# A change to a kernel

A Trainium2 kernel in Tile. Each change is traced through the code before it is run; then its result is given, and at the end why.

## The inputs

From the reference program:

~~~python
D_MODEL = 1024
BATCH = 1
SEQ = 512
DEPTH = 2
A_HEADS = 4
A_KDIM = 128
A_VDIM = 128
A_CHUNK = 64
B_GROUPS = 4
B_GDIM = 128
B_CHUNK = 128
C_QHEADS = 8
C_KVHEADS = 2
C_HDIM = 64
C_WINDOW = 128
C_BLOCK = 128
ROPE_THETA = 500000.0
ROPE_DIM = C_HDIM // 4
N_BRANCH = 3
D_FF = 4 * D_MODEL
EPS = 1e-6
A_KW = A_HEADS * A_KDIM
A_VW = A_HEADS * A_VDIM
B_W = B_GROUPS * B_GDIM
C_QW = C_QHEADS * C_HDIM
C_KVW = C_KVHEADS * C_HDIM
BRANCH_W = A_VW
SPLIT_SIZES = (A_KW, A_VW, A_KW, A_KW, A_VW, B_W, B_W, C_QW, C_KVW, C_KVW, N_BRANCH * D_MODEL)
D_IN = sum(SPLIT_SIZES)
kernel_name = 'hybrid_hgrn2_gmlp_swa_encoder'
_drawn_inputs = setup_inputs
def setup_inputs(seed: int = 0) -> dict:
    key = jax.random.key(seed)
    ks = jax.random.split(key, 14)
    f32 = jnp.float32
    def nrm(k, shape, scale):
        return jax.random.normal(k, shape, f32) * scale
    return {
        'x': nrm(ks[0], (BATCH, SEQ, D_MODEL), 1.0),
        'w_in': nrm(ks[1], (DEPTH, D_MODEL, D_IN), D_MODEL ** -0.5),
        'ln1': 1.0 + nrm(ks[2], (DEPTH, D_MODEL), 0.02),
        'lb_logits': nrm(ks[3], (DEPTH, 2, A_KW), 0.5),
        'a_norm': 1.0 + nrm(ks[4], (DEPTH, A_VDIM), 0.02),
        'w_s': nrm(ks[5], (DEPTH, B_GROUPS, B_CHUNK, B_CHUNK), B_CHUNK ** -0.5),
        'b_s': 1.0 + nrm(ks[6], (DEPTH, B_GROUPS, B_CHUNK), 0.1),
        'sink': nrm(ks[7], (DEPTH, C_QHEADS), 0.5),
        'w_br': nrm(ks[8], (DEPTH, N_BRANCH, BRANCH_W, D_MODEL), BRANCH_W ** -0.5),
        'w_out': nrm(ks[9], (DEPTH, D_MODEL, D_MODEL), D_MODEL ** -0.5),
        'ln2': 1.0 + nrm(ks[10], (DEPTH, D_MODEL), 0.02),
        'w_up': nrm(ks[11], (DEPTH, D_MODEL, D_FF), D_MODEL ** -0.5),
        'w_down': nrm(ks[12], (DEPTH, D_FF, D_MODEL), D_FF ** -0.5),
        'final_norm': 1.0 + nrm(ks[13], (D_MODEL,), 0.02),
    }
def setup_inputs(seed=0):
    import zlib
    import numpy as np
    out = dict(_drawn_inputs(seed))
    spreads = {}
    factors = {}
    for name, (base, spread) in spreads.items():
        noise = np.random.default_rng([zlib.crc32(name.encode()), seed]).standard_normal(out[name].shape)
        drawn = base * np.exp(spread * noise) if base else spread * noise
        out[name] = jnp.asarray(drawn.astype(out[name].dtype))
    for name, factor in factors.items():
        out[name] = (out[name] * factor).astype(out[name].dtype)
    return out
~~~

## The kernel

This version passes the check below. Parts that the changes do not touch are left out, as marked.

~~~python
import contextlib
import math
import numpy as np
import concourse.bass as bass
from concourse import mybir
F32 = mybir.dt.float32
F32R = mybir.dt.float32r
U8 = mybir.dt.uint8
AF = mybir.ActivationFunctionType
ALU = mybir.AluOpType
P = 128
S = 512
D = 1024
KT = D // P
# ... lines 15 to 17 left out
CW = 1024
# ... lines 19 to 22 left out
A_Q, A_I, A_FF, A_FB, A_G, B_U, B_V = [i * 512 for i in range(7)]
C_Q, C_K, C_V, G_Z = 3584, 4096, 4224, 4352
def ap_of(t, off, dims):
    return bass.AP(tensor=t.tensor, offset=t.offset + off, ap=[t.ap[0]] + dims)
def pairs(t, off=0):
    return ap_of(t, off, [[1, S // 2], [S // 2, 2]])
def by_two(pt):
    return pt.rearrange("p (a b) -> p a b", b=2)
def natural(t):
    return t.rearrange("p (a b) -> p a b", a=2)
def sorted_(pt):
    return ap_of(pt, 0, [[1, 2], [2, S // 2]])
def _chunk_keys():
    res = []
# ... lines 37 to 48 stand in the diff
        for qd in range(4):
            res += [(l, "up", qd, q, i) for q in range(4) for i in range(2)]
# ... lines 51 to 57 stand in the diff
    ctr = [0]
    pools = []
    def pool(**kw):
        p = tc.tile_pool(**kw)
        pools.append(p)
        return p.__enter__()
    cst = pool(name="cst", bufs=1)
    sb = pool(name="sb", bufs=1)
    pad = pool(name="pad", bufs=1)
    ps = pool(name="ps", bufs=4, space=bass.MemoryType.PSUM)
    dram = pool(name="dram", bufs=1, space=bass.MemoryType.DRAM)
    SLOTS = {"x": 16, "l": 8, "l2": 4, "tv": 8, "rb": 1, "jk": 1,
# ... lines 70 to 76 stand in the diff
    BANKS = {"m": 2, "a": 2, "c": 2, "s": 2}
    GROUPS = (("m", "m", "c", "c"), ("a", "a", "s", "s"))
    WR, WB, NZ, NCT, NSM = 3, 3, 3, 4, 3
    WQ = {"t3": 4, "b21": 2, "b22": 2}
    def nm(s):
        ctr[0] += 1
        return f"{s}_{ctr[0]}"
    def T(tag, name, dt=F32):
        where = part[HOME[tag]] if tag in HOME else sb
        return where.tile([P, S], dt, tag=tag, bufs=SLOTS[tag], name=nm(name))
# ... lines 87 to 106 left out
    def PT(tag, name):
        return ps.tile([P, S], F32, tag="p_" + tag, bufs=BANKS[tag], name=nm(name))
    boost = [False]
    def hp():
        return tc.high_priority() if boost[0] else contextlib.nullcontext()
    class later:
        def __init__(self, n):
            self.n = n
        def __enter__(self):
            tc.cur_priority += self.n
        def __exit__(self, *e):
            tc.cur_priority -= self.n
# ... lines 119 to 123 left out
    with hp():
# ... lines 125 to 128 left out
    wp = PT("s", "warm")
    for _ in range(10):
        nc.tensor.matmul(wp.rearrange("p (a b) -> p a b", a=4), warm, ap_of(warm, 0, [[0, 4], [1, P]]), start=True, stop=True)
# ... lines 132 to 148 left out
    def wload(*key):
        if key in ready:
            return ready.pop(key)
        with hp():
            raw = sb.tile([P, CW], F32, tag="wr", bufs=WR, name=nm("wr"))
            with tc.issue_after(last_u[0].ins) if key[:3] == (0, "f", 1) else contextlib.nullcontext():
                last_w[0] = nc.sync.dma_start(raw, ws[CHUNK[key]])
            return wsplit(raw, CHUNK[key] if key[1:] in SUMMED else None)
    def W(tag):
        return part["wt" if tag == "t3" else "wq"].tile([P, CW], F32, tag=tag, bufs=WQ[tag], name=nm(tag))
    class Unit:
        def __init__(self, *key, behind=None):
            self.key, self.t, self.behind = key, {}, behind
        def chunk(self, q, i):
            return ws[CHUNK[self.key + (q, i)]]
        def load(self, what):
            q = {"b11": 0, "t3": 1, "b22": 2, "b21": 3}[what]
            tag = what if what != "b11" else "t3" if self.key[1] == "un" else "wr"
            ts = self.t[what] = []
            for i in range(2):
                t = W(tag) if tag != "wr" else sb.tile([P, CW], F32, tag="wr", bufs=WR, name=nm("wr"))
                with hp(), tc.issue_after(self.behind[0].ins) if self.behind and what == "t3" else contextlib.nullcontext():
                    d = nc.sync.dma_start(t, self.chunk(q, i))
                    if self.key == (0, "un", 0):
                        last_u[0] = d
                ts.append(t)
            if what == "t3":
                self.add("t3", 2)
        def add(self, what, q):
            with hp():
                for i in range(2):
                    with tc.issue_after(self.behind[0].ins) if self.behind else contextlib.nullcontext():
                        nc.gpsimd.dma_start(self.t[what][i], self.chunk(q, i), accum_op=ALU.add)
    def whl():
        return (sb.tile([P, CW], F32R, tag="wh", bufs=WB, name=nm("wh")),
                sb.tile([P, CW], F32R, tag="wl", bufs=WB, name=nm("wl")))
    cast_i, sub_i, halves_i, third = [None], [None], [None], [None]
    def wsplit(raw, chunk=None):
        hi, lo = whl()
        cast_i[0] = nc.scalar.copy(hi, raw)
        if chunk is not None:
            nc.scalar.activation(lo, hi.bitcast(F32), AF.Copy, scale=-1.0)
            nc.gpsimd.dma_start(lo, ws[chunk].bitcast(F32R), accum_op=ALU.add)
            return hi, lo
        sub_i[0] = nc.vector.tensor_tensor(lo, raw, hi.bitcast(F32), ALU.subtract)
        return hi, lo
    def mm3(pt, whi, wlo, xhi, xlo, first, last):
        o, xh, xl = by_two(pt), pairs(xhi), pairs(xlo)
        nc.tensor.matmul(o, whi, xh, start=first, stop=False)
        nc.tensor.matmul(o, whi, xl, start=False, stop=False)
        return nc.tensor.matmul(o, wlo, xh, start=False, stop=last)
    def proj_part(xs, pt, w, ks):
        hi, lo = w
        for k in ks:
            c = slice(k * P, (k + 1) * P)
            i = mm3(pt, hi[:, c], lo[:, c], xs[k][0], xs[k][1], k == 0, k == KT - 1)
        return i
    def proj(xs, name, *key, bank="m"):
        return proj_w(xs, name, wload(*key), bank=bank, late=key[1:] in SUMMED)
    def proj_w(xs, name, w, koff=0, bank="m", late=False):
        hi, lo = w
        pt = PT(bank, name)
        if late:
            o = by_two(pt)
            for k, x in enumerate(xs):
                for y in x:
                    nc.tensor.matmul(o, hi[:, k * P:(k + 1) * P], pairs(y), start=k == 0 and y is x[0], stop=False)
            for k, x in enumerate(xs):
                nc.tensor.matmul(o, lo[:, k * P:(k + 1) * P], pairs(x[0]), start=False, stop=k == len(xs) - 1)
            return pt
        for k, x in enumerate(xs):
            c = slice((koff + k) * P, (koff + k + 1) * P)
            mm3(pt, hi[:, c], lo[:, c], x[0], x[1], k == 0, k == len(xs) - 1)
        return pt
    def proj_four(xs, name, *key):
        pts = [PT(tag, name) for tag in ("m", "m", "a", "a")]
        for i in range(4):
            hi, lo = wload(*key, i)
# ... lines 227 to 232 left out
    def proj_tok(xs, name, key, group, mid=None):
        pts = [PT(tag, name) for tag in GROUPS[group]]
        nk = len(xs)
        for i in range(nk // 2):
            hi, lo = wload(*key, i)
            for k2 in range(2):
                k = 2 * i + k2
                h, l_ = pairs(hi, k2 * S), pairs(lo, k2 * S)
                turned = mid() if mid and k == nk // 2 - 1 else None
                for t in range(4):
                    tt = slice(t * P, (t + 1) * P)
                    xh, xl = xs[k][0][:, tt], xs[k][1][:, tt]
# ... lines 245 to 250 left out
    def split(src, hi, lo, scale=None):
        if scale is None:
            halves_i[0] = nc.scalar.copy(hi, src)
            return nc.vector.tensor_tensor(lo, src, hi.bitcast(F32), ALU.subtract)
        else:
            nc.scalar.activation(hi, src, AF.Copy, scale=scale)
            return nc.vector.scalar_tensor_tensor(lo, src, scale, hi.bitcast(F32), ALU.mult, ALU.subtract)
# ... lines 258 to 265 left out
        pt = PT("s", "bc")
# ... lines 267 to 271 left out
    def norm_feat(l, xf, xrows):
        n = Norm()
        n.xs, n.xf = [], xf
        n.xs.append(x0_first)
        for k in range(1, KT):
            hi, lo = T("x", "xh", F32R), T("x", "xl", F32R)
# ... lines 278 to 289 left out
    def norm_tok(which, l, xr, put=None, unit=1.0):
        n = Norm()
        n.xs, n.xf = [None] * KT, [None] * KT
# ... lines 293 to 296 left out
        def turn(fl, ts, banks="ssss"):
            w = len(ts) * P
            c0 = ts[0] * P
            for d in range(4 * fl, 4 * fl + 4):
# ... lines 301 to 313 left out
                parts = [x[:, c0:c0 + w] for x in n.xs[d]]
# ... lines 315 to 322 left out
        n.add, n.turn, n.end = add, turn, end
        return n
    def norm_rows(n):
        pt = bcast(n.rc)
        n.rb = T("rb", "rb")
        nc.scalar.copy(n.rb, pt)
    HT = 2 * P
# ... lines 330 to 345 left out
    def left_x(n):
        res = []
# ... lines 348 to 356 left out
    def block_products(unit, chain, product, on, nxt=None, order=(1, 7, 6, 2, 5, 4, 3), between=None, inner=None, ahead={}, apart=False, marks=(), apart_sums=False):
# ... lines 358 to 419 left out
    def by_token(hs):
        def product(n, pt, p, ks, hl, start):
            t = slice(p * P, (p + 1) * P)
            for k in ks:
                xh, xl = hs[k][n]
                c = (k % 2) * S
                o, h, l_ = by_two(pt), pairs(hl[0], c), pairs(hl[1], c)
                nc.tensor.matmul(o, xh[:, t], h, start=start and k == 0, stop=False, skip_group_check=True)
                nc.tensor.matmul(o, xl[:, t], h, start=False, stop=False, skip_group_check=True)
                i = nc.tensor.matmul(o, xh[:, t], l_, start=False, stop=k == 3, skip_group_check=True)
            return i
        return product
# ... lines 432 to 443 left out
    def up(unit, nxt, xo, between=None, ahead={}):
# ... lines 445 to 447 left out
        def product(n, pt, p, ks, hl, start):
            for k in ks:
                xh, xl = (ap_of(x, 0, [[1, P], [P, 2]]) for x in xo[k][n])
# ... lines 451 to 465 left out
        def half(which, p, src):
            hi, lo = first[p] if which == 1 else fresh()
# ... lines 468 to 545 left out
    waiting, at_copy = [], [None]
# ... lines 547 to 595 left out
    def a_head(l, h, ex, q, vt, oa):
        at = part["br"].tile([P, 4, P], F32, tag="at", bufs=2, name=nm("at"))
# ... lines 598 to 608 left out
        def put(pt, mi):
            nc.vector.copy_predicated(diag, ap_of(amask_t, mi * 32, [[0, 4], [1, 32]]), pt)
# ... lines 611 to 613 left out
        nc.vector.tensor_tensor(qq, ap_of(ex, R, [[2 * S, 2], [1, S]]), ap_of(q, 0, [[0, 2], [1, S]]), ALU.mult)
# ... lines 615 to 618 left out
        for li, L in enumerate(LEVELS):
            nb = 256 // L
            def turns(t, gap):
                def cols(c0, w):
                    if w <= L:
                        return ap_of(t, c0 + (c0 // L % 2) * gap, [[1, w]])
                    return ap_of(t, c0, [[2 * L, w // (2 * L)], [gap + L, 2], [1, L]])
                return cols
            k_, q_ = turns(ex, 2 * S), turns(qq, S)
            if L < 32:
                kt_ = T("a", "kt")
                nc.scalar.copy(kt_.rearrange("p (b h i) -> p b h i", b=nb, h=2), ap_of(ex, 0, [[2 * L, nb], [2 * S + L, 2], [1, L]]))
# ... lines 631 to 645 left out
            for o_ap, i_, istep in ((ap_of(ex, X, [[Y + L - X, 2]] + d), PP + 1, R - PP - 1), (ap_of(qq, 0, [[S + L, 2]] + d), R + 1, PP - R - 1)):
                nc.vector.tensor_tensor(o_ap, o_ap, ap_of(ex, i_, [[istep, 2]] + z), ALU.mult)
            nc.vector.tensor_tensor(ap_of(ex, R, [[2 * S, 2], [1, nb]]), ap_of(ex, R, [[2 * S, 2], [2, nb]]), ap_of(ex, R + 1, [[2 * S, 2], [2, nb]]), ALU.mult)
# ... lines 649 to 651 left out
        for dr, (ko, qo) in enumerate(((0, P), (P, 0))):
            pt = PT("a", "kT")
# ... lines 654 to 657 left out
            ps_ = PT("a", "stp")
# ... lines 659 to 669 left out
        po = PT("a", "av")
        for tt in range(4):
            c = slice(tt * P, (tt + 1) * P)
            parts = [(at[:, tt], vt[tt][:, h * P:(h + 1) * P])]
            if tt > 0:
                parts.append((qds[0][:, (tt - 1) * P:tt * P], sts[0][:, tt - 1]))
            if tt < 3:
                parts.append((qds[1][:, c], sts[1][:, tt]))
            for i, (w_, m_) in enumerate(parts):
                nc.tensor.matmul(po[:, c], w_, m_, start=i == 0, stop=i == len(parts) - 1)
        sq = T("jk", "asq")
        ss = SM("ss", 4)
        for tt in range(4):
            c = slice(tt * P, (tt + 1) * P)
# ... lines 684 to 687 left out
        nc.vector.tensor_tensor(o.rearrange("p (a b) -> p a b", a=4), po.rearrange("p (a b) -> p a b", a=4), ap_of(rc, 0, [[1, 4], [0, P]]), ALU.mult)
        pt = PT("a", "oT")
        for tt in range(4):
            c = slice(tt * P, (tt + 1) * P)
            nc.tensor.transpose(pt[:, c], o[:, c], id_t)
        on = T("l", "on")
        nc.scalar.activation(on, pt, AF.Copy, scale=anorm_ap(l))
        oa.append(on)
        yield
    def steps(run, n):
        for _ in range(n):
            with hp():
                next(run)
    def overlap(run, tail, side, between):
        for i in range(len(LEVELS)):
            steps(run, 1)
            if i < 4:
                steps(tail, 1)
            if i:
                next(side, None)
# ... lines 708 to 713 left out
    def x_load(k):
        t = T("l", "x")
        with hp():
# ... lines 717 to 719 left out
    x0_first = T("x", "xh", F32R), T("x", "xl", F32R)
    with hp():
        nc.scalar.activation(x0_first[0], x0[0], AF.Copy, scale=ln_ap("ln1", 0, 0))
    raw, hi, lo = sb.tile([P, CW], F32, tag="wr", bufs=WR, name=nm("wr")), *whl()
    for i in range(2):
        c = slice(i * S, (i + 1) * S)
        nc.sync.dma_start(raw[:, c], ws[CHUNK[(0, "bu", 0)], :, c])
        if i == 0:
            with hp():
                for j in range(2):
                    h = slice(j * HT, (j + 1) * HT)
                    nc.scalar.copy(hi[:, h], raw[:, h])
                nc.vector.scalar_tensor_tensor(x0_first[1], x0[0], ln_ap("ln1", 0, 0), x0_first[0].bitcast(F32), ALU.mult, ALU.subtract)
                nc.vector.tensor_tensor(lo[:, c], raw[:, c], hi[:, c].bitcast(F32), ALU.subtract)
        else:
            split(raw[:, c], hi[:, c], lo[:, c])
    ready[(0, "bu", 0)] = hi, lo
    x_load(1)
    ready[(0, "bu", 1)] = wload(0, "bu", 1)
    for k in range(2, KT):
# ... lines 740 to 742 left out
        nc.sync.dma_start(raw, ws[CHUNK[key]])
        ready[key] = wsplit(raw)
    for i in range(8):
        t = T("tv", "xt")
        nc.sync.dma_start(t, xt[:, i // 2, (i % 2) * S:(i % 2 + 1) * S])
        x0r.append(t)
    id_t = const(ident, [P, P], name="id_t")
    n1 = norm_feat(0, x0, x0r)
# ... lines 751 to 758 stand in the diff
        def evac(pt, tag, name):
            t = T(tag, name)
            with hp():
                nc.vector.tensor_tensor(natural(t), sorted_(pt), natural(n1.rb), ALU.mult)
            return t
        def a_ffb(h):
            z2 = Z2("z2") if h else None
            parts = [z2[:, d] if h else T("zt", "z2") for d in range(2)]
            for d in range(2):
                pt = proj(xs, f'f{h}', l, 'f', h, d)
                with hp():
                    nc.vector.tensor_tensor(natural(parts[d]), sorted_(pt), natural(n1.rb), ALU.mult)
            return a_gates(l, h, z2 if h else parts, lbs)
        def gates_0():
            return a_ffb(0), evac(proj(xs, "q", l, "q", 0), "l", "q")
        def project_0():
            pts = [proj(xs, "f0", l, "f", 0, d, bank="c") for d in range(2)]
            norm_rows(n1)
            z2 = [evac(pt, "zt", "z2") for pt in pts]
            return z2, proj(xs, "q", l, "q", 0, bank="s")
        def evac_0(z2, pt):
            return z2, evac(pt, "l", "q")
        def gelu2(z, after=None):
            sq = T("jk", "gs")
            nc.scalar.activation(sq, z, AF.Square, scale=math.sqrt(GA))
            nc.vector.scalar_tensor_tensor(sq, sq, 1.0, z, ALU.add, ALU.mult)
            with tc.issue_after(after.ins) if after else contextlib.nullcontext():
                nc.scalar.activation(sq, sq, AF.Tanh, scale=GC)
            nc.vector.scalar_tensor_tensor(z, sq, 1.0, z, ALU.add, ALU.mult)
            return z
        def project_bu():
            if l:
                norm_rows(n1)
            pts = proj_four(xs, "bu", l, "bu")
            if l == 0:
                head_0.extend(project_0())
            return [evac(pt, "l2", "bu") for pt in pts]
# ... lines 796 to 798 left out
        hx = left_x(n1)
        if l == 0:
            head_0 = evac_0(*head_0)
        if l == 0:
            unit = Unit(l, "un", 0)
            for what in ("b11", "t3", "b21", "b22"):
                unit.load(what)
# ... lines 806 to 813 left out
        def on_tok(which, p, pt):
            A, V = nc.scalar, nc.vector
            lo_, hi_ = slice(p, p + 1), slice(2 + p, 3 + p)
            if which == "P12":
                vt[p] = T("tv", "vt")
                A.activation(vt[p], pt, AF.Copy, scale=rc[:, lo_])
            elif which == "P16":
                vt[2 + p] = T("tv", "vt")
                A.activation(vt[2 + p], pt, AF.Copy, scale=rc[:, hi_])
            elif which == "P7":
                bv[2 + p] = T("tv", "bv")
                A.activation(bv[2 + p], pt, AF.Copy, scale=sc[:, 10 + p:11 + p])
# ... lines 826 to 829 left out
            else:
                bv[p] = T("tv", "bv")
                A.activation(bv[p], pt, AF.Copy, scale=sc[:, 8 + p:9 + p])
        def on_gate(i):
            w = {}
            def keep(z, t, fl):
                nc.scalar.dma_start(thd[:, i * 4 + t, fl * S:(fl + 1) * S], z)
            def on(which, p, pt):
                A, V = nc.scalar, nc.vector
                if which in ("P16", "P7"):
                    w[which, p] = T("zt", "zt")
                    A.copy(w[which, p], pt)
                elif which in ("P12", "P1653"):
                    z, fl = T("zt", "zt"), int(which == "P1653")
                    A.activation(z, pt, AF.Tanh, scale=sc[:, 4 * fl + p:4 * fl + p + 1])
                    keep(z, p, fl)
                else:
                    z = w.pop(({"P165": "P7", "P74": "P16"}[which], p))
                    V.tensor_tensor(z, z, pt, ALU.add)
                    t, fl, c = {"P165": (2 + p, 1, 6 + p), "P74": (2 + p, 0, 2 + p)}[which]
                    A.activation(z, z, AF.Tanh, scale=sc[:, c:c + 1])
                    keep(z, t, fl)
            return on
        early = 1 if l else None
        def first_u():
# ... lines 855 to 864 stand in the diff
        end("G")
        end("wq")
        end("wt")
        begin("Y1")
        begin("br")
        if l == 0:
            amask_t = cst.tile([P, 5 * 32], U8, name="amask_t")
            am = T("a", "am")[:, 0:5 * 32]
# ... lines 873 to 884 left out
        run = a_head(l, 0, *head_0, vt, oa)
        steps(run, len(LEVELS))
        for i in range(4):
            gelu2(bu[i])
        for t in range(4):
            v = gelu2(bv[t], third[0] if l and t == 3 else None)
            st = SM("bn", 6)
            nc.vector.bn_stats(st, v)
            mv = SM("mv", 2)
            nc.vector.bn_aggr(mv, st)
            rs = SM("lr", 1)
            nc.vector.tensor_scalar(rs, mv[:, 1:2], 4 * EPS, None, ALU.add)
            nc.gpsimd.tensor_tensor(rs, rs, mhalf_t[:, 0:1], ALU.pow)
# ... lines 898 to 904 stand in the diff
            bb = ap_of(bsb_t, g * P, [[0, 4], [1, P]])
            nc.vector.tensor_tensor(y.rearrange("p (a b) -> p a b", a=4), pt.rearrange("p (a b) -> p a b", a=4), bb, ALU.add)
            nc.vector.scalar_tensor_tensor(bu[g], y, 0.5, bu[g], ALU.mult, ALU.mult)
            yb.append(bu[g])
        def y_split(ys, tag):
            res = []
            for y in ys:
                hi, lo = T(tag, "yh", F32R), T(tag, "yl", F32R)
                split(y, hi, lo)
# ... lines 914 to 931 stand in the diff
        def silu(z, after):
            th = T("jk", "th")
            with tc.issue_after(after.ins):
                nc.scalar.activation(th, z, AF.Tanh, scale=0.5)
            nc.vector.scalar_tensor_tensor(z, th, 1.0, z, ALU.add, ALU.mult)
        for t, view in ((cos_t, natural), (sin_t, sorted_)):
            nc.vector.tensor_tensor(view(t), view(t), natural(n1.rb), ALU.mult)
        def rot(pt, name):
            sh, z = T("g", "sh"), T("ch", name)
            with hp():
                nc.vector.stream_shuffle(sh, pt, list(range(8, 16)) + list(range(8)) + list(range(16, 32)))
                nc.vector.tensor_tensor(natural(z), sorted_(pt), natural(cos_t), ALU.mult)
            nc.vector.tensor_tensor(sh, sh, sin_t, ALU.mult)
            nc.vector.tensor_tensor(natural(z), natural(z), sorted_(sh), ALU.add)
            return z
        def project(h):
            return a_ffb(h), evac(proj(xs, "q", l, "q", h), "q", "q")
        def head(h, gq, between={}):
            nonlocal run
            nxt = a_head(l, h, *gq, vt, oa)
            overlap(nxt, run, banded, between)
            run = nxt
        head_1 = project(1)
        lo64, hi64 = slice(0, 64), slice(64, 128)
        ckp = proj(xs, "ck", l, "ck")
        ck = rot(ckp, "ck")
        cvT = evac(proj(xs, "cv", l, "cv"), "ch", "cv")
        k2 = [T("tv", "k2", F32R), T("tv", "k2", F32R)]
        klz = [T("tv", "kl", F32R), T("tv", "kl", F32R)]
        for g, r in enumerate((lo64, hi64)):
            nc.scalar.copy(k2[g][lo64], ck[r])
            nc.scalar.copy(k2[g][hi64], ck[r])
            nc.gpsimd.memset(klz[g][hi64 if g == 0 else lo64].bitcast(F32), 0.0)
            nc.vector.tensor_tensor(klz[g][r], ck[r], k2[g][r].bitcast(F32), ALU.subtract)
        cv = T("ch", "cvt")
        def turn_v():
            pt = PT("c", "vT")
            for n in range(4):
                nc.tensor.transpose(pt[:, n * P:(n + 1) * P], cvT[:, n * P:(n + 1) * P], id_t)
            nc.scalar.copy(cv, pt)
        def c_q(j):
            z = rot(proj(xs, "cq", l, "cq", j), "cq")
            qs = [T("ch", "q2", F32R), T("ch", "q2", F32R)]
            for h, (r, o) in enumerate(((lo64, hi64), (hi64, lo64))):
                with tc.issue_after(at_copy[0].ins) if j == 0 else contextlib.nullcontext():
# ... lines 977 to 980 left out
        def c_scores(j, n, qs):
# ... lines 982 to 984 left out
            mx, sums, es = SM("mx", 2), SM("su", 2), SM("es", 2)
            Ps = []
            for h in range(2):
                hd = j * 2 + h
                t = slice(n * P, (n + 1) * P)
                pt = PT("c", "sc")
                o = by_two(pt[:, :nk])
                for i, kk in enumerate((k2[h], klz[h])):
                    nc.tensor.matmul(o, qs[h][:, t], ap_of(kk, lo_ * P, [[1, nk // 2], [nk // 2, 2]]), start=i == 0, stop=i == 1)
                s = CT("sc")
                nc.vector.tensor_tensor_reduce(natural(s[:, :nk]), ap_of(pt, 0, [[1, 2], [2, nk // 2]]), natural(cmask_t[:, mo:mo + nk]), -0.125, snk_t[:, l * 8 + hd:l * 8 + hd + 1], ALU.add, ALU.min, mx[:, h:h + 1])
                Ps.append(s)
            for h in range(2):
                nc.scalar.activation(Ps[h][:, :nk], Ps[h][:, :nk], AF.Exp, scale=-1.0, bias=mx[:, h:h + 1], accum_out=sums[:, h:h + 1])
            nc.vector.tensor_tensor(es, mx, snk_t[:, l * 8 + 2 * j:l * 8 + 2 * j + 2], ALU.subtract)
# ... lines 1000 to 1002 left out
            for h in range(2):
                if h == 0:
                    nc.vector.tensor_scalar(Ps[h][:, :nk], Ps[h][:, :nk], es[:, h:h + 1], None, ALU.mult)
                else:
                    nc.scalar.activation(Ps[h][:, :nk], Ps[h][:, :nk], AF.Copy, scale=es[:, h:h + 1])
            return j, n, lo_, hi_ - lo_, Ps
        def c_out(j, n, lo_, nb, Ps):
# ... lines 1010 to 1012 left out
            for h in range(2):
                pt = PT("s", "pT")
                for b in range(nb):
                    c = slice(b * P, (b + 1) * P)
                    nc.tensor.transpose(pt[:, c], Ps[h][:, c], id_t)
                nc.scalar.copy(pT[:, :nb, h], pt[:, :nb * P].rearrange("p (a b) -> p a b", a=nb))
            po = PT("s", "po")
            TOGETHER.append(([], False))
            for b in range(nb):
                kb = (lo_ + b) * P
                for h, r in enumerate((lo64, hi64)):
                    i = nc.tensor.matmul(po[r, 0:P], cv[:, kb + h * 64:kb + (h + 1) * 64], pT[:, b, h], start=b == 0, stop=b == nb - 1, tile_position=(0, h * 64), skip_group_check=True)
                    TOGETHER[-1][0].append(i.ins.name)
            nc.scalar.copy(yc[j][:, n * P:(n + 1) * P], po[:, 0:P])
        def gates(tag, i, fl):
            res = []
            for t in range(4):
                z = T(tag, "th")
                nc.gpsimd.dma_start(z, thd[:, i * 4 + t, fl * S:(fl + 1) * S])
                res.append(z)
            return res
# ... lines 1034 to 1040 stand in the diff
                for n in range(4):
                    cur = c_scores(j, n, qs)
                    if (j, n) == (0, 0):
                        turn_v()
                    if n == 1 and j < 3:
                        nxt = c_q(j + 1)
                    if prev is not None:
                        c_out(*prev)
                    prev = cur
                    yield
                qs = nxt
            c_out(*prev)
        banded = c_run()
        head(1, head_1, {2: lambda: fill(0), 5: lambda: fill(1)})
# ... lines 1055 to 1073 stand in the diff
                        kept.append(T("l", "mC"))
                    m = th[t] if fl else kept[t]
                    with hp():
                        i = nc.vector.scalar_tensor_tensor(m, th[t], 1.0, pts[t], ALU.add, ALU.mult)
                    if fl == 0:
# ... lines 1079 to 1084 stand in the diff
            with tc.issue_after(first_c.ins):
                nc.vector.scalar_tensor_tensor(oa[h], oa[h], 0.5, sg[h], ALU.mult, ALU.mult)
                split(oa[h], hi, lo)
            ys.append((hi, lo))
        end("br")
        begin("Y2")
        mcs = []
        def turn_sum(fl):
            for d in range(4 * fl, 4 * fl + 4):
                pt = PT("s" if fl else "c", "mT")
                for t in range(4):
                    tp = nc.tensor.transpose(pt[:, t * P:(t + 1) * P], mcs[fl][t][:, (d % 4) * P:(d % 4 + 1) * P], id_t)
# ... lines 1097 to 1116 stand in the diff
                    with tc.issue_after(summed[0].ins) if fl and t > 1 else contextlib.nullcontext():
                        nc.vector.scalar_tensor_tensor(th[t], th[t], 1.0, pts[t], ALU.add, ALU.mult)
                    nc.vector.tensor_tensor(mc[t], mc[t], th[t], ALU.add)
            mcs.append(mc)
            if fl == 0:
                turn_sum(0)
        xr = [[T("l", "xr"), T("l", "xr")] for _ in range(4)]
        def residual():
            for fl in range(2):
                for t in range(4):
                    with tc.issue_after(last_w[0].ins):
                        nc.gpsimd.dma_start(xr[t][fl], xsrc[:, t, fl * S:(fl + 1) * S])
        xf, xo, xb, xa = [None] * KT, [{} for _ in range(4)], [None] * 4, [None] * 4
        Z4("xf")
        def put_x(d, src, g):
            V = nc.vector
            t = xf[d] = Z() if d < 4 else T("h", "xf")
            nc.scalar.activation(t, src, AF.Copy, scale=g)
            if d < 4:
                p1 = T("l2", "x1", F32R).rearrange("p (a b) -> p a b", a=2)
                split(t[:, 0:HT], p1[:, 0], p1[:, 1])
                xo[d][1] = p1[:, 0], p1[:, 1]
                b_ = xb[d] = T("tv", "xb", F32R), T("tv", "xb", F32R)
                sd = T("rb", "sd")[:, 0:HT]
                V.tensor_tensor(sd, t[:, 0:HT], t[:, HT:], ALU.subtract)
                xo[d][7] = two(b_, 0)
                split(sd, *xo[d][7])
            else:
                d -= 4
                sa = xa[d] = T("h", "sa")
                V.tensor_tensor(sa[:, 0:HT], t[:, HT:], xf[d][:, HT:], ALU.subtract)
                V.scalar_tensor_tensor(sa[:, HT:], sa[:, 0:HT], -1.0, xf[d][:, 0:HT], ALU.mult, ALU.subtract)
                a_ = T("x", "xh", F32R), T("x", "xl", F32R)
                split(sa, *a_)
                xo[d][5], xo[d][6] = two(a_, 0), two(a_, 1)
        def rest_of_x():
            for d in range(4):
                v_ = T("x", "xh", F32R), T("x", "xl", F32R)
                split(xf[d + 4], *v_)
                xo[d][2], xo[d][4] = two(v_, 0), two(v_, 1)
        def last_of_x():
            with tc.issue_after(sub_i[0].ins):
                for d in range(4):
                    sd = T("h", "sd")[:, 0:HT]
                    nc.vector.scalar_tensor_tensor(sd, xf[d + 4][:, 0:HT], -1.0, xa[d][:, HT:], ALU.mult, ALU.subtract)
                    xo[d][3] = two(xb[d], 1)
                    split(sd, *xo[d][3])
        n2 = norm_tok("ln2", l, xr, put_x)
        for fl in range(2):
            pts = proj_tok(ms, "wo", (l, "wo", fl), fl, None if fl else lambda: (residual(), turn_sum(1))[1])
            for t in range(4):
                with hp():
                    nc.vector.scalar_tensor_tensor(xr[t][fl], pts[t], 0.5, xr[t][fl], ALU.mult, ALU.add)
                    n2.add(t, fl)
            if fl == 0:
                with hp():
# ... lines 1173 to 1178 left out
        unit = Unit(l, "up", 0, behind=last_m)
        for what in ("b11", "t3", "b21", "b22"):
            unit.load(what)
        def rest_of_norm(mm):
            with hp():
                with tc.issue_after(mm.ins):
# ... lines 1185 to 1189 left out
        n1 = norm_tok("ln1", l + 1, xr, None, 1.0 / math.sqrt(D) if last else 1.0)
        fn_t, held = [], []
        def finish(ts):
            n = len(ts)
            ss = SM("s4", 4)[:, 0:n]
            nc.vector.scalar_tensor_tensor(ss, ap_of(n1.ss, 2 * ts[0], [[2, n]]), EPS, ap_of(n1.ss, 2 * ts[0] + 1, [[2, n]]), ALU.add, ALU.add)
# ... lines 1196 to 1198 left out
        def scaled(ts, rc):
            for i, t in enumerate(ts):
                nc.scalar.activation(xr[t][0], xr[t][0], AF.Copy, scale=rc[:, i:i + 1])
# ... lines 1202 to 1205 left out
        def done(t, fl):
# ... lines 1207 to 1209 left out
            if last:
# ... lines 1211 to 1214 left out
                elif (t, fl) == (1, 1):
                    with tc.issue_after(sq.ins):
# ... lines 1217 to 1228 left out
        for qd in range(4):
            nxt = Unit(l, "dn", qd)
            hs, ahead, marks = up(unit, nxt, xo) if qd else up(unit, nxt, xo, factors, {4: rest_of_x, 5: last_of_x})
            if l == 0 and qd == 1:
                with tc.issue_after(marks[0][0].ins):
                    lbs = lower_bounds()
            unit, nxt = nxt, Unit(l, "up", qd + 1) if qd < 3 else None if last else Unit(l + 1, "un", 0)
# ... lines 1236 to 1243 left out
            down(qd, unit, nxt, hs, ahead, xr, r2, nr2, done, last, marks)
            unit = nxt
        if not last:
            with hp():
# ... lines 1248 to 1253 left out
def _chunks(w_in, w_br, w_out, w_up, w_down):
    def tproj(w, cols):
        return w[:, cols].reshape(KT, P, P).transpose(1, 0, 2).reshape(P, CW)
    def halves(w, r, cols):
        return rows(w, r, cols.reshape(S // 2, 2).T.reshape(S))
    def rows(w, r, cols):
        return w[r:r + 2 * P, cols].reshape(2, P, S).transpose(1, 0, 2).reshape(P, CW)
    def col(base, i):
        return np.arange(base + i * P, base + (i + 1) * P)
    qcols = [np.concatenate([np.arange(C_Q + j * 64, C_Q + j * 64 + 64), np.arange(C_Q + (4 + j) * 64, C_Q + (4 + j) * 64 + 64)]) for j in range(4)]
    crows = np.concatenate([q - C_Q for q in qcols])
    quads = ((0, 0), (0, 1), (1, 1), (1, 0))
    def make(l, kind, *a):
        wi = w_in[l]
        if kind == "bu":
            return rows(wi, a[0] * 2 * P, np.arange(B_U, B_U + S))
# ... lines 1270 to 1276 stand in the diff
        if kind == "q":
            return tproj(wi, col(A_Q, a[0]))
        if kind == "ck":
            return tproj(wi, col(C_K, 0))
        if kind == "cv":
            return tproj(wi, col(C_V, 0))
        if kind == "cq":
# ... lines 1284 to 1293 stand in the diff
            return halves(w[crows] if br == 2 else w, i * 2 * P, np.arange(fl * S, (fl + 1) * S))
        if kind == "wo":
            return halves(w_out[l], a[1] * 2 * P, np.arange(a[0] * S, (a[0] + 1) * S))
        if kind == "up":
            qd, q, i = a
            kh, fh = quads[q]
            return rows(w_up[l], kh * S + i * 2 * P, np.arange(qd * D + fh * S, qd * D + (fh + 1) * S))
        qd, q, i = a
        kh, fh = quads[q]
        return halves(w_down[l], qd * D + kh * S + i * 2 * P, np.arange(fh * S, (fh + 1) * S))
    return np.stack([make(*k) for k in _chunk_keys()])
def _host(x, w_in, ln1, lb_logits, a_norm, w_s, b_s, sink, w_br, w_out, ln2, w_up, w_down, final_norm):
    a = {}
    xT = np.ascontiguousarray(x[0].T.reshape(KT, P, S).transpose(1, 0, 2))
    a["xT"] = xT
    a["xt"] = np.ascontiguousarray(x[0].reshape(4, P, D).transpose(1, 0, 2))
    a["ws"] = _chunks(w_in, w_br, w_out, w_up, w_down)
    a["fnb"] = final_norm.reshape(1, D)
    a["x0v"] = np.concatenate([
        ln1.reshape(16, P).T, ln2.reshape(16, P).T, final_norm.reshape(8, P).T, a_norm.reshape(2, P).T,
        lb_logits.reshape(16, P).T, xT[:, 0]], axis=1)
    a["bsb"] = np.ascontiguousarray(b_s.reshape(1, 1024))
    a["snk"] = np.ascontiguousarray(sink.reshape(2, 2, 4).transpose(0, 2, 1).reshape(1, 16))
    a["wst"] = np.ascontiguousarray(w_s.transpose(0, 3, 1, 2)).reshape(DEPTH, P, S)
    f = np.float32
    inv = np.power(f(500000.0), -np.arange(8, dtype=f) * f(2.0 / 16)).astype(f)
    ang = (np.arange(S, dtype=f)[:, None] * inv[None, :]).astype(f)
    cos, sin = np.cos(ang).astype(f).T, np.sin(ang).astype(f).T
    rope = np.zeros((P, 2, S), f)
# ... lines 1323 to 1328 left out
    rope[:, 1] = rope[:, 1].reshape(P, 2, S // 2).transpose(0, 2, 1).reshape(P, S)
    a["rope"] = rope
    i, j = np.arange(P)[:, None], np.arange(P)[None, :]
    cm = np.zeros((P, 3 * P), f)
    cm[:, :P] = np.where(j >= i, 0.0, NEG)
    cm[:, 2 * P:] = np.where(j <= i, 0.0, NEG)
# ... lines 1335 to 1338 left out
    a["amask"] = np.concatenate([np.concatenate([m[r:r + 32, r:r + 32] for r in range(0, P, 32)]) for m in am], axis=1).astype(f)
    a["ident"] = np.eye(P, dtype=f)
    return a
_NAMES = ["x0v", "xT", "xt", "ws", "fnb", "bsb", "snk", "wst", "rope", "cmask", "amask", "ident"]
def _together(order):
    at = {n: float(k) for k, n in enumerate(order)}
    for names, first in TOGETHER:
        k = (min if first else max)(at[n] for n in names)
        for j, n in enumerate(names):
            at[n] = k + (j + 1) / 64 if first else k - (len(names) - j) / 64
    return sorted(order, key=at.get)
def kernel(**inputs):
# ... lines 1351 to 1353 left out
    host = _host(**{k: np.asarray(v) for k, v in inputs.items()})
    arrays = {f"in_{name}_dram": np.ascontiguousarray(host[name]) for name in _NAMES}
    def build(order):
        nc = _bacc.Bacc("TRN2", target_bir_lowering=False, num_devices=1, dynamic_dma_scratch_size=4096)
        args = [nc.dram_tensor(n, v.shape, mybir.dt.from_np(v.dtype), kind="ExternalInput").ap() for n, v in arrays.items()]
        args.append(nc.dram_tensor("out_0_dram", (P, 4, D), F32, kind="ExternalOutput").ap())
# ... lines 1360 to 1371 left out
    o = np.asarray(r.results[0]["out_0_dram"])
    return np.ascontiguousarray(o.transpose(1, 0, 2).reshape(S, D))[None]
~~~

## The check

Each version is built for the chip and then run in the instruction-level simulator with its race detector on. The run must end, and the outputs must be finite and agree with the reference within bounds. A version can fail by a data race, a semaphore race, a deadlock, NaN or inf, wrong values, a read of memory that it has not written, or a refusal by the build. The simulator fills memory that was never written with NaN and refuses most reads of bytes that still belong to an earlier tile. Tile gives a tile its slot at its first write; tiles of one tag take their slots in the order in which the code first writes them, while other ready work may be reordered; a deadlock over slots is found when the kernel is built.

## Change 1, to the kernel above

~~~diff
--- before.py
+++ after.py
@@ -37,12 +37,11 @@
     for l in range(DEPTH):
         res += [(l, "bu", i) for i in range(4)]
         res += [(l, "f", 0, 0), (l, "f", 0, 1), (l, "q", 0)]
-        res += [(l, "un", u, q, i) for u in range(3) for q in range(4) for i in range(2)]
+        res += [(l, "un", u, q, i) for u in range(4) for q in range(4) for i in range(2)]
         for h in range(1, NH):
             res += [(l, "f", h, 0), (l, "f", h, 1), (l, "q", h)]
         res += [(l, "ck"), (l, "cv")] + [(l, "cq", j) for j in range(4)]
-        for d in range(KT):
-            res += [(l, "gz", d)] + [(l, "yb", d // 2)] * (d % 2 == 0)
+        res += [(l, "yb", a) for a in range(4)]
         res += [(l, "ag", h) for h in range(NH)]
         res += [(l, "y", br, fl, i) for br in (2, 0) for fl in range(2) for i in range(2)]
         res += [(l, "wo", fl, i) for fl in range(2) for i in range(4)]
@@ -51,7 +50,7 @@
             res += [(l, "dn", qd, q, i) for q in range(4) for i in range(2)]
     return res
 CHUNK = {k: i for i, k in enumerate(_chunk_keys())}
-SUMMED = [("f", 1, 1), ("q", 1), ("ck",), ("cv",), ("cq", 0), ("cq", 1), ("gz", 0), ("gz", 1), ("cq", 2), ("f", 2, 0), ("f", 2, 1), ("q", 2), ("cq", 3)]
+SUMMED = [("f", 1, 1), ("q", 1), ("ck",), ("cv",), ("cq", 0), ("cq", 1), ("cq", 2), ("f", 2, 0), ("f", 2, 1), ("q", 2), ("cq", 3)]
 TOGETHER = []
 def trunk(tc, x0v, xT, xt, ws, fnb, bsb, snk, wst, rope, cmask, amask, ident, out):
     nc = tc.nc
@@ -70,7 +69,7 @@
              "xs": 16, "zt": 6,
              "yh": 8,
              "q": 2, "a": 3, "ao": 1, "g": 2, "ch": 7,
-             "yi": 16, "th": 8, "mg": 4,
+             "yi": 16, "th": 4, "mg": 4,
              "h": 26, "u": 4}
     HOME = {t: p for p, ts in {"G": ("xs", "zt"), "Y1": ("yh",), "br": ("q", "a", "ao", "g", "ch"), "Y2": ("yi", "th", "mg"), "mlp": ("h", "u")}.items() for t in ts}
     part = {}
@@ -751,8 +750,8 @@
     lbs = None
     xsrc = xt
     xspill = dram.tile([P, 4, D], F32, name="xspill")
-    thd = dram.tile([P, 8, D], F32, name="thd")
-    mgd = dram.tile([P, KT, S], F32, name="mgd")
+    thd = dram.tile([P, 12, D], F32, name="thd")
+    mbd = dram.tile([P, 4, D], F32, name="mbd")
     mcd = dram.tile([P, 4, S], F32, name="mcd")
     for l in range(DEPTH):
         xs = n1.xs
@@ -855,10 +854,10 @@
             bu.extend(project_bu())
             if early == 0:
                 head_0.extend(gates_0())
-        for u in range(3):
-            nxt = Unit(l, "un", u + 1) if u < 2 else None
+        for u in range(4):
+            nxt = Unit(l, "un", u + 1) if u < 3 else None
             inner = (first_u if u == 0 and l else None) if u != early else lambda: head_0.extend(gates_0())
-            block_products(unit, "csc"[u], by_token(hx), on_gate(u - 1) if u else on_tok, nxt, inner=inner)
+            block_products(unit, "cscs"[u], by_token(hx), on_gate(u - 1) if u else on_tok, nxt, inner=inner)
             unit = nxt
             if l == 0 and u == 1:
                 head_0 = a_gates(l, 0, head_0[0], lbs), head_0[1]
@@ -898,7 +897,7 @@
             nc.vector.tensor_scalar(v, v, mv[:, 0:1], rs[:, 0:1], ALU.subtract, ALU.mult)
         yb = []
         for g in range(4):
-            pt = PT("s", "mx")
+            pt = PT("c", "mx")
             for n in range(4):
                 nc.tensor.matmul(pt[:, n * P:(n + 1) * P], bv[n][:, g * P:(g + 1) * P], wst_t[:, g * P:(g + 1) * P], start=True, stop=True)
             y = T("g", "yb")
@@ -914,18 +913,23 @@
                 res.append((hi, lo))
             return res
         ys = y_split(yb, "yh")
-        wbr = [None]
-        def merge_b(d):
-            z = evac(proj(xs, "gz", l, "gz", d), "l2", "gz")
-            with hp():
-                nc.scalar.activation(z, z, AF.Tanh, scale=0.5)
-            if d % 2 == 0:
-                wbr[0] = wload(l, "yb", d // 2)
-            yp = proj_w(ys, "yB", wbr[0], (d % 2) * 4)
-            m = T("g", "mg")
-            with hp():
-                nc.vector.scalar_tensor_tensor(natural(m), natural(z), 1.0, sorted_(yp), ALU.add, ALU.mult)
-            nc.gpsimd.dma_start(mgd[:, d], m)
+        def merge_b(a):
+            hi, lo = wload(l, "yb", a)
+            for p in range(2):
+                th = T("l2", "thB")
+                parts = mbd[:, 2 * p:2 * p + 2, a * HT:(a + 1) * HT]
+                nc.gpsimd.dma_start(th.rearrange("p (a b) -> p a b", a=2), thd[:, 2 * p:2 * p + 2, a * HT:(a + 1) * HT])
+                pt = PT("m", "yB")
+                for j in range(2):
+                    t, o = slice((2 * p + j) * P, (2 * p + j + 1) * P), by_two(pt[:, j * HT:(j + 1) * HT])
+                    for k, (xh, xl) in enumerate(ys):
+                        h, l_ = (ap_of(w, k * HT, [[1, P], [P, 2]]) for w in (hi, lo))
+                        nc.tensor.matmul(o, xh[:, t], h, start=k == 0, stop=False)
+                        nc.tensor.matmul(o, xl[:, t], h, start=False, stop=False)
+                        nc.tensor.matmul(o, xh[:, t], l_, start=False, stop=k == 3)
+                with hp():
+                    nc.vector.scalar_tensor_tensor(th, th, 1.0, pt, ALU.add, ALU.mult)
+                nc.gpsimd.dma_start(parts, th.rearrange("p (a b) -> p a b", a=2))
         sg = []
         def gate_a():
             sg.append(evac(proj(xs, "ag", l, "ag", len(sg)), "l2", "ag"))
@@ -1034,7 +1038,7 @@
         def fill(*ds):
             with later(30000):
                 for d in ds:
-                    merge_b(d)
+                    gate_a() if d is None else merge_b(d)
         def c_run():
             prev, qs = None, c_q(0)
             for j in range(4):
@@ -1055,19 +1059,17 @@
         head(2, project(2))
         fill(2, 3)
         head(3, project(3))
-        steps(run, 4)
+        steps(run, 3)
         for _ in banded:
             pass
-        fill(4, 5, 6, 7)
+        fill(None, None, None, None)
         with later(30000):
-            for h in range(4):
-                gate_a()
             ys = y_split(yc, "yh")
             for z in sg:
                 silu(z, halves_i[0])
             kept = []
             for fl in range(2):
-                th = gates("ch", 0, fl)
+                th = gates("ch", 1, fl)
                 pts = proj_tok(ys, "yC", (l, "y", 2, fl), 0)
                 for t in range(4):
                     if fl == 0:
@@ -1079,6 +1081,11 @@
                         first_c = i
                     if fl:
                         nc.gpsimd.dma_start(mcd[:, t], m)
+                    else:
+                        nc.gpsimd.dma_start(m, mbd[:, t, 0:S], accum_op=ALU.add)
+                if fl == 0:
+                    with later(-30000), hp(), tc.issue_after(first_c.ins):
+                        next(run)
         ys = []
         for h in range(4):
             hi, lo = T("tv", "yh", F32R), T("tv", "yl", F32R)
@@ -1097,20 +1104,18 @@
                 if d % 4 == 1:
                     pair = tp
                 hi, lo = T("yi", "mgh", F32R), T("yi", "mgl", F32R)
-                m = T("th", "mB")
-                last_m[0] = nc.gpsimd.dma_start(m, mgd[:, d])
                 with hp():
-                    summed[0] = nc.vector.tensor_tensor(m, m, pt, ALU.add)
-                    split(m, hi, lo)
+                    summed[0] = split(pt, hi, lo)
                 ms[d] = (hi, lo)
             return pair
         ms, summed, last_m = [None] * KT, [None], [None]
         for fl in range(2):
-            th = gates("th" if fl else "l2", 1, fl)
+            th = gates("th" if fl else "l2", 2, fl)
             mc = kept if fl == 0 else [T("mg", "mC") for _ in range(4)]
             if fl:
                 for t in range(4):
                     nc.gpsimd.dma_start(mc[t], mcd[:, t])
+                    last_m[0] = nc.gpsimd.dma_start(mc[t], mbd[:, t, S:], accum_op=ALU.add)
             pts = proj_tok(ys, "yA", (l, "y", 0, fl), fl)
             for t in range(4):
                 with hp():
@@ -1270,7 +1275,7 @@
         if kind == "un":
             u, q, i = a
             kh, fh = quads[q]
-            base = (A_I, B_V)[fh] if u == 0 else G_Z + (2, 0)[u - 1] * D + fh * S
+            base = (A_I, B_V)[fh] if u == 0 else G_Z + (1, 2, 0)[u - 1] * D + fh * S
             return halves(wi, kh * S + i * 2 * P, np.arange(base, base + S))
         if kind == "f":
             return tproj(wi, col((A_FF, A_FB)[a[1]], a[0]))
@@ -1284,10 +1289,9 @@
             return tproj(wi, qcols[a[0]])
         if kind == "ag":
             return tproj(wi, col(A_G, a[0]))
-        if kind == "gz":
-            return tproj(wi, col(G_Z + D, a[0]))
         if kind == "yb":
-            return w_br[l][1][:, a[0] * 2 * P:(a[0] + 1) * 2 * P].reshape(4, P, 2, P).transpose(1, 2, 0, 3).reshape(P, CW)
+            cols = a[0] * 2 * P + np.arange(2 * P).reshape(P, 2).T.reshape(2 * P)
+            return w_br[l][1][:, cols].reshape(4, P, 2 * P).transpose(1, 0, 2).reshape(P, CW)
         if kind == "y":
             br, fl, i = a
             w = w_br[l][br]
~~~

### Trace

1. The diff, hunk by hunk.
- Chunk keys: "un" grows from 3 to 4 units, "gz" keys go, "yb" keys become a = 0..3.
- SUMMED loses the two "gz" keys.
- SLOTS: "th" goes from 8 to 4.
- DRAM: thd grows to 12 rows; mgd [P,KT,S] is replaced by mbd [P,4,D], token-major.
- Unit loop: four units, chains "cscs", on_gate(0..2).
- "mx" moves from PSUM tag "s" to "c".
- merge_b(a): loads th ("l2") from thd, matmuls into PT("m"), stores to mbd.
- fill accepts None for gate_a.
- steps(run, 4) becomes 3; the last next(run) moves after the yC fl=0 block; C gates use index 1; mbd is accumulated into kept by DMA.
- turn_sum splits straight from PSUM; A gates use index 2; mbd[:, t, S:] is accumulated into mc.
- Host: unit gate order (1,2,0); new "yb" layout.

2. Gate indices. Does each branch read its own gate? Unit u=1 has base G_Z+1·D (branch B), and on_gate(0) writes `thd[:, i * 4 + t, ...]`, rows 0..3. u=2 (branch C) writes rows 4..7 and u=3 (branch A) rows 8..11. merge_b reads rows 0..3, `gates("ch", 1, fl)` rows 4..7, `gates(..., 2, fl)` rows 8..11. Row 11 is the last of 12. All writes sit in the unit loop, ahead of the reads. The mapping agrees.

3. Coverage of merge_b. The printed calls are fill(0), fill(1), fill(2, 3), so a = 0..3 fill columns a·256..a·256+255 for p = 0,1 (token tiles 0..3). mbd is complete before `mbd[:, t, 0:S]` and `mbd[:, t, S:]` are read. fill(None ×4) gives the four gate_a calls that were removed below it.

4. Column order of yB. The host sets cols[j] = base+2j for j<128 and base+2(j−128)+1 for j≥128. The moving operand `ap_of(w, k * HT, [[1, P], [P, 2]])` at (i,b) reads position i+128b, which is column base+2i+b. `by_two` puts it at output position 2i+b, so the output is in natural order. The `halves` layout with `pairs` gives the gate units natural order in the same way, so thd matches. The chunk is reshape(4,P,256).transpose(1,0,2): partition p, offset k·256, weight row k·128+p. That contracts against ys[k], group k on partitions. The highest offset is 768+255 = 1023 < CW. Output partitions are tokens (2p+j)·128.., and th holds [token tile 2p+a][256 columns] against pt halves j. These match.

5. Two groups in one bank. Does start for j=1 spoil j=0? The Trainium skill, "PSUM — Partial Sum Buffer", states that a first matmul clears the written-bits of the whole bank but not the data, and that matmuls complete in program order. The twelve matmuls of j=0 (columns 0..255) end before j=1 starts on columns 256..511. No later matmul touches j=0's columns, and the VectorE read follows both. The groups are sequential and never open together, so both sums survive.

6. Scale. Old B term: (tanh(0.5·z)+1)·yB. New: th from on_gate, times pt, with the same `(th + 1.0) * pt` form as C and A. The factor sc is defined in left-out lines and serves all three gates alike. The sum B+C+A then takes the 0.5 at "wo".

7. Accumulating DMAs. The Trainium skill, "DMA: Bandwidth & Descriptors", puts accumulation on GpSimd only, and says that sharing a queue does not order two DMAs. Both new ones use `nc.gpsimd`, F32 to F32, with an SBUF destination. For fl=0: VectorE writes kept[t], the DMA adds to it, and `tensor_tensor(mc[t], mc[t], th[t])` reads it later. For fl=1: the copy from mcd and the add from mbd both write tile mc[t]. Tile tracks these as write-after-write and read-after-write on the tile and emits the waits. mbd is a pool tile in DRAM, and its stores precede the reads in trace order. Layer 1's stores follow layer 0's reads through the same tracking.

8. `split(pt, hi, lo)` from PSUM. ScalarE copies pt to hi. VectorE reads pt and hi, which is one PSUM input. The subtract depends on hi, so the two engines never touch the bank together. split returns the VectorE instruction, the same engine that `issue_after(summed[0].ins)` needs. last_m[0] is set at fl=1, before `Unit(l, "up", 0, behind=last_m)` loads.

9. Slots of "th" (4). The mB tiles are gone, and only `gates("th", 2, 1)` takes four tiles. They are released after the adds into mc. The count fits exactly.

10. Slots of "l2" (4). bu[0..3] hold all four after project_bu. Can thB get one? bu becomes yb and is released by `y_split(yb, "yh")` before merge_b. Each thB is freed by its store. The four "ag" tiles follow the eight thB tiles in write order and live until the multiply into oa. The A gates at fl=0 come after that. No thB waits on anything behind it.

11. The deferred next(run). Old code ran four tail steps, and `overlap` also runs four, so 3+1 reaches the final yield without exhausting the generator. That last step makes "on" with tag "l" (8 slots). kept is now written before on_3: on_0..2 (3), kept (4), on_3 (1) total 8. The final set equals the old one. Head 0's q was released long before, as were the x or xr tiles of tag "l". The oa tiles free at their split, ahead of xr. The total is 8 of 8.

12. Ordering edges on that step. `issue_after(first_c.ins)` holds its VectorE work behind first_c. first_c needs pts[0] in GROUPS[0] (m,m,c,c), ys of yc in "yh", the gates in "ch" and kept[0]. Head 3's tail holds "a" banks and "br" tiles. The yield points are left out. Head 3's tail also has a "jk" tile, "asq", which shares its tag with the silu "th" tiles. The silus need only sg and halves_i, neither of which depends on head 3's tail. If asq were written earlier and held until step 4, silu would wait for it, but first_c does not need silu. oa[3] is appended before the h loop reads it. No cycle forms.

13. "mx" on tag "c". The four tiles are each drained by `tensor_tensor(y, pt, bb)`. Earlier "c" tiles belong to the finished unit loop; later ones ("sc", "vT") follow in write order. The fourth unit reuses the wq tags, and its adds repeat those of u=2. The body of block_products is left out. SBUF use shrinks by 8 KiB per partition in Y2.

14. Weighing. No fault was found in indices, layouts, bank groups or slot counts. The remaining risk is a slot deadlock in left-out lines, since "l" and "th" are exactly full. The riskiest new access is the accumulate into mc[t] straight after the mcd copy. It is closed by both DMAs naming the same tile `mc[t]`, which Tile orders. The forecast is a pass.

Verdict before the run: it passes the check (chance of passing: 77 in 100).

### Result

The version passed the check.

## Why change 1 passed

A near version deadlocked:

~~~text
DeadlockException: Deadlock detected!
Tile th_844_4467 (needed by I-4468, InstDMACopy from kernel.py::1035) is waiting for a slot of tag 'ch' of pool 'br_315' (bufs=7); all of that tag's slots are held by th_820_4368, th_821_4370, th_822_4372, th_823_4374, th_841_4461, th_842_4463, th_843_4465.
Tile thB_804_4282 (needed by I-4283, InstDMACopy from kernel.py::921) is waiting for a slot of tag 'l2' of pool 'sb' (bufs=4); all of that tag's slots are held by ag_469_2503, ag_474_2536, ag_671_3551, ag_800_4274.
Tile yC_824_4376 (needed by I-4386, InstMatmult from kernel.py::246) is waiting for a slot of tag 'p_m' of pool 'ps' (bufs=2); all of that tag's slots are held by yB_805_4284, yB_807_4313.
[cut]
~~~

From that version to this one:

~~~diff
--- before.py
+++ after.py
@@ -1056,12 +1056,12 @@
             c_out(*prev)
         banded = c_run()
-        head(1, head_1, {2: lambda: fill(None, None), 5: lambda: fill(0)})
+        head(1, head_1, {2: lambda: fill(0), 5: lambda: fill(1)})
         head(2, project(2))
-        fill(None, 1)
+        fill(2, 3)
         head(3, project(3))
         steps(run, 3)
         for _ in banded:
             pass
-        fill(2, None, 3)
+        fill(None, None, None, None)
         with later(30000):
             ys = y_split(yc, "yh")
~~~

The most fragile place is tag "l2", which has four slots and is now shared by the "thB" tiles of `merge_b` and the "ag" tiles of `gate_a`. Tiles of one tag are first written in code order, so a tile may wait only while at least one holder's release does not need it. An "ag" tile is freed only at `scalar_tensor_tensor(oa[h], oa[h], 0.5, sg[h], ...)`, which is issued after `first_c`. `first_c = i` is set for every `t` at `fl == 0`, so it ends as the instruction that writes `kept[3]`. In the write order of tag "l", `kept[3]` comes after `kept[0]`, whose writer reads `pts[0]` of "yC" in a "p_m" bank.

This version calls `fill(0)`, `fill(1)` and `fill(2, 3)`, and only then `fill(None, None, None, None)`. All eight thB tiles (4 × 2) are therefore written before any ag tile, and each is freed by its own store to `mbd`.

The near version ends with `fill(2, None, 3)`, so the fourth ag precedes `merge_b(3)`. Its message shows thB_804_4282 waiting for "l2", held by four ag tiles. yB_805_4284 and yB_807_4313 hold both "p_m" slots, because their only reader needs thB. yC_824_4376 waits for "p_m", so `first_c` never runs and the ag tiles are never freed. The "ch" wait likely follows from the same stall; the message is cut. The rule comes from the code's slot counts and is confirmed by the message.

The trace in hindsight. Step 10 decided it: the four ag tiles follow the eight thB tiles in write order, the order the near version broke. Step 12 is false in one detail: `first_c = i` is set again for every `t` at `fl == 0`, so `first_c` reads `pts[3]` (a "c" bank) and writes `kept[3]`, and reaches `pts[0]` and `kept[0]` through the write order of tag "l". Its finding that no cycle forms stands. Step 6 assumed the left-out `sc` serves all gates alike. Steps 11 to 13 rested on left-out yield points, releases and the body of `block_products`. Step 11 could not count any users of tag "l" in left-out lines. The result settles these for the build and the simulator: no slot deadlock on "l", "th" or "jk", and values within bounds. It settles nothing about the chip. Step 14 named the accumulate into `mc[t]` as riskiest and listed "l" and "th" as full, but left out "l2", where the near version deadlocked.

To carry over. When a change gives a tag a new short-lived tile beside long-lived ones, list the writes of that tag in code order. Check that no short-lived tile comes after long-lived tiles fill every slot while their release depends on it, including through a PSUM tag.
